# A change to a kernel

A Trainium2 kernel in Tile for eight cores. Each change is traced through the code before it is run; then its result is given, and at the end why.

## The inputs

From the reference program:

~~~python
D_MODEL = 2048
BATCH = 1
SEQ = 256
DEPTH = 1
HEAD_DIM = 128
N_HEADS = D_MODEL // HEAD_DIM
H_A = N_HEADS // 2
H_B = N_HEADS - H_A
D_A = H_A * HEAD_DIM
D_B = H_B * HEAD_DIM
D_PROJ = 3 * D_A + 3 * D_B + H_B
DILATED_PATTERNS = ((128, 1), (512, 4), (2048, 16))
NUM_BUCKETS = 32
MAX_DISTANCE = 2048
FOX_BLOCK = 128
D_FF = ((8 * D_MODEL // 3 + 127) // 128) * 128
RMS_EPS = 1e-6
NEG_INF = -1e30
ATTN_SCALE = HEAD_DIM ** -0.5
kernel_name = "hybrid_dilated_fox_macaron"
_drawn_inputs = setup_float32
def setup_float32(seed: int = 0) -> dict:
    key = jax.random.key(0)
    ks = jax.random.split(key, 17)
    f32 = jnp.float32
    def gain(k, shape):
        return (1.0 + 0.02 * jax.random.normal(k, shape)).astype(f32)
    x = jax.random.normal(ks[0], (BATCH, SEQ, D_MODEL), f32)
    ffn1_norm = gain(ks[1], (DEPTH, D_MODEL))
    ffn1_w_in = jax.random.normal(ks[2], (DEPTH, D_MODEL, 2 * D_FF), f32) * D_MODEL ** -0.5
    ffn1_w_out = jax.random.normal(ks[3], (DEPTH, D_FF, D_MODEL), f32) * D_FF ** -0.5
    mix_norm = gain(ks[4], (DEPTH, D_MODEL))
    w_in = jax.random.normal(ks[5], (DEPTH, D_MODEL, D_PROJ), f32) * D_MODEL ** -0.5
    q_norm_a = gain(ks[6], (DEPTH, HEAD_DIM))
    k_norm_a = gain(ks[7], (DEPTH, HEAD_DIM))
    q_norm_b = gain(ks[8], (DEPTH, HEAD_DIM))
    k_norm_b = gain(ks[9], (DEPTH, HEAD_DIM))
    forget_bias = (jnp.linspace(1.0, 4.0, H_B, dtype=f32)[None, :]
                   + 0.1 * jax.random.normal(ks[10], (DEPTH, H_B), f32))
    rel_bias_table = 0.5 * jax.random.normal(ks[11], (NUM_BUCKETS, H_A), f32)
    w_out = jax.random.normal(ks[12], (DEPTH, D_A + D_B, D_MODEL), f32) * (D_A + D_B) ** -0.5
    ffn2_norm = gain(ks[13], (DEPTH, D_MODEL))
    ffn2_w_in = jax.random.normal(ks[14], (DEPTH, D_MODEL, 2 * D_FF), f32) * D_MODEL ** -0.5
    ffn2_w_out = jax.random.normal(ks[15], (DEPTH, D_FF, D_MODEL), f32) * D_FF ** -0.5
    return {"x": x, "ffn1_norm": ffn1_norm, "ffn1_w_in": ffn1_w_in, "ffn1_w_out": ffn1_w_out,
            "mix_norm": mix_norm, "w_in": w_in, "q_norm_a": q_norm_a, "k_norm_a": k_norm_a,
            "q_norm_b": q_norm_b, "k_norm_b": k_norm_b, "forget_bias": forget_bias,
            "rel_bias_table": rel_bias_table, "w_out": w_out, "ffn2_norm": ffn2_norm,
            "ffn2_w_in": ffn2_w_in, "ffn2_w_out": ffn2_w_out}
def setup_float32(seed=0):
    import zlib
    import numpy as np
    out = dict(_drawn_inputs(seed))
    spreads = {}
    factors = {'ffn1_norm': 6.069,
     'mix_norm': 6.224,
     'q_norm_a': 8.0,
     'k_norm_a': 8.0,
     'q_norm_b': 8.0,
     'k_norm_b': 8.0,
     'ffn2_norm': 7.337}
    for name, (base, spread) in spreads.items():
        noise = np.random.default_rng([zlib.crc32(name.encode()), seed]).standard_normal(out[name].shape)
        drawn = base * np.exp(spread * noise) if base else spread * noise
        out[name] = __import__('jax').numpy.asarray(drawn.astype(out[name].dtype))
    for name, factor in factors.items():
        out[name] = (out[name] * factor).astype(out[name].dtype)
    return out
def setup_inputs():
    return {k: jnp.asarray(v).astype(jnp.bfloat16) for k, v in setup_float32(0).items()}
~~~

## The kernel

This version passes the check below. Lines that stand in the diff are not repeated here, as marked.

~~~python
import math
import numpy as np
import concourse.bass as bass
from concourse import mybir
BF = mybir.dt.bfloat16
FH = mybir.dt.float16
F32 = mybir.dt.float32
ACT = mybir.ActivationFunctionType
ALU = mybir.AluOpType
AX = mybir.AxisListType
D = 2048
FF = 5504
FS = FF // 8
EPS = 1e-6
NEG = -1e30
SCALE = 128 ** -0.5
GROUPS = [list(range(8))]
def input_shard_spec():
    return {}
def _bucket_table():
    d = np.arange(256)
    x = np.log(np.maximum(d.astype(np.float32), np.float32(1.0)) / np.float32(16)) / np.float32(math.log(128.0))
# ... lines 23 to 32 stand in the diff
    dist = 255 - u
    ok = (dist >= 0) & (dist < 256)
    dd = np.clip(dist, 0, 255)
    cnt = (dd <= 128).astype(np.int64) + (dd % 4 == 0) + (dd % 16 == 0)
    live = ok & (cnt > 0)
    t[0, :, 0:384] = np.where(live, np.log(np.maximum(cnt, 1)), NEG)[None]
    t[1, :, 0:384] = np.where(ok, 0.0, NEG)[None]
    for b in range(32):
        t[0, b, 384:768] = live & (bucket[dd] == b)
    t[1, :, 768:772] = 1.0
    return c, t
def kernel(tc, ins, outs):
    nc = tc.nc
    out = outs[0]
    cdat, tdat = _consts()
    cst_d = nc.inline_tensor(cdat, name="cst")
    typ_d = nc.inline_tensor(tdat, name="typ")
    skew_d = nc.dram_tensor("skew", (2, 128 * 384 + 512), F32, kind="Internal")
    ET = mybir.EngineType
    with tc.sbuf_pool(name="wpool", bufs=1) as wp, tc.sbuf_pool(name="work", bufs=1) as wk, \
            tc.psum_pool(name="ps", bufs=8) as pp, \
            tc.manual_schedule(engines={ET.PE, ET.Activation, ET.DVE, ET.Pool, ET.SP}):
        nc.scalar.preload_act_table_set("silu_and_others")
        pid = nc.sync.partition_id()
        typ = pid // 4
        hp = pid % 4
# ... lines 59 to 94 stand in the diff
                    for gu in range(2):
# ... lines 96 to 173 stand in the diff
            inc = cc.remote_dma_broadcast_einops(dst[:], src[:], remote_sem=s, **kw)
            cc.wait_inc(s, inc, acquire=[dst[:]])
        def norm_send(cc, xns, g, dst):
            n = len(xns)
            ss = wk.tile([128, n], F32, name="ss", tag=f"ss{n}", bufs=2)
            for i, xn in enumerate(xns):
                sq = wk.tile([128, 256], F32, name="sq", tag="sqrow")
                nc.scalar.activation(sq[:], xn, ACT.Square, accum_out=ss[:, i:i + 1])
            yield
            pm = psum()
            nc.tensor.matmul(pm[:, 0:n], blk, ss[:], start=True, stop=True)
            rs = wk.tile([128, n], F32, name="rs", tag=f"rs{n}", bufs=2)
            nc.vector.tensor_scalar(rs[:], pm[:, 0:n], EPS, None, ALU.add)
            nc.gpsimd.tensor_tensor(rs[:], rs[:], mhalf[:, 0:n], ALU.pow)
            hhs = []
            for i, xn in enumerate(xns):
                hh = wk.tile([128, 256], FH, name="hh", bufs=2)
                nc.vector.scalar_tensor_tensor(hh[:], xn, rs[:, i:i + 1], g[:], ALU.mult, ALU.mult)
                hhs.append(hh)
            yield
            pt = psum(FH)
            for i, hh in enumerate(hhs):
                for fh in range(2):
                    nc.tensor.transpose(pt[:, (i * 2 + fh) * 128:(i * 2 + fh + 1) * 128],
                                        hh[:, fh * 128:(fh + 1) * 128], idh[:])
            sd = wk.tile([128, n * 256], FH, name="sd", tag=f"sd{n}")
            for i in range(n):
                nc.vector.tensor_copy(
                    sd[:, i * 256:(i + 1) * 256].rearrange("p (c h t) -> p h t c", c=8, h=2),
                    pt[:, i * 256:(i + 1) * 256].rearrange("p (h t c) -> p h t c", h=2, c=8))
            bcast(cc, dst, sd, repeat="R p f -> S p R f")
            yield
        def reduce(rcv, idn, xprev, dst):
            ps = psum()
            for r in range(8):
                nc.tensor.matmul(ps[:, 0:256], idn[:], rcv[:, r, :], start=(r == 0), stop=(r == 7))
            nc.vector.tensor_tensor(dst, ps[:, 0:256], xprev, ALU.add)
        def chain(cc, rcv, idn, xprev, dst, g, ag):
            reduce(rcv, idn, xprev, dst)
            yield from norm_send(cc, [dst], g, ag)
        evn = [0]
        def evac(dst, src):
            evn[0] += 1
            if evn[0] % 2:
                nc.scalar.copy(dst, src)
            else:
                nc.vector.tensor_copy(dst, src)
        def swig(hid, j0, nj, ts, gate, up):
            nt = ts.stop - ts.start
            sg = wk.tile([128, nj, nt], F32, name="sg", tag="sg", bufs=2)
            nc.scalar.activation(sg[:], gate, ACT.Silu)
            nc.vector.tensor_tensor(hid[:, j0:j0 + nj, ts], sg[:], up, ALU.mult)
        def tail(hid, ts, ps_t):
            sg = wk.tile([48, 128], F32, name="sgt", tag="sgt")
            up = wk.tile([48, 128], F32, name="upt", tag="upt")
# ... lines 229 to 240 stand in the diff
                if i == len(cols) - 1:
                    if g < 2:
                        swig(hid, g * 2, 2, ts, b0[:, 0:256].rearrange("p (j t) -> p j t", j=2),
                             b0[:, 256:512].rearrange("p (j t) -> p j t", j=2))
                    else:
                        swig(hid, 4, 1, ts, b0[:, 0:128].unsqueeze(1), b0[:, 128:256].unsqueeze(1))
                        tail(hid, ts, b0[:, 256:384])
                yield
        def in_group_wide(w, g, rhs, hid):
            bs = [psum(), psum()]
            for k in range(16):
                for gu in range(2):
                    for a in range(2):
                        nc.tensor.matmul(bs[gu][:, a * 256:(a + 1) * 256],
                                         w[:, k, gu, g * 256 + a * 128:g * 256 + a * 128 + 128], rhs(k),
                                         start=(k == 0 and a == 0), stop=(k == 15), skip_group_check=True)
            swig(hid, g * 2, 2, slice(0, 256), bs[0][:].rearrange("p (j t) -> p j t", j=2),
                 bs[1][:].rearrange("p (j t) -> p j t", j=2))
        def partial(cc, lhs, w, nj, dst):
            snd = wk.tile([128, D], BF, name="snd", bufs=2)
            for n in range(4):
                ps = psum()
                for j in range(nj):
                    nc.tensor.matmul(ps[:], lhs(j), w[:, j, n * 512:(n + 1) * 512],
                                     start=(j == 0), stop=(j == nj - 1))
                evac(snd[:, n * 512:(n + 1) * 512], ps[:])
                if n == 3:
                    bcast(cc, dst, snd, rearrange="R (S t) (c f) -> S (t c) R f", sizes={"t": 16, "f": 256})
                yield
        def drain(g):
            for _ in g:
                pass
        def go(g, n=1):
            for _ in range(n):
                next(g, None)
        x1 = [wp.tile([128, 256], F32, name=f"x1{h}") for h in range(2)]
# ... lines 277 to 352 stand in the diff
                for i in range(2):
                    nc.vector.scalar_tensor_tensor(
                        qkT[h][:, 2 * i:2 * i + 2, :].rearrange("p a b -> p (a b)"),
# ... lines 356 to 374 stand in the diff
                for i in range(2):
# ... lines 376 to 385 stand in the diff
                nm = wk.tile([128, 2], F32, name="nm")
                nc.vector.tensor_reduce(nm[:], lg[:], AX.X, ALU.max, negate=True)
                pr = wk.tile([128, 2, nk], BF, name="pr", tag=f"pr{h}")
                den = wk.tile([128, 2], F32, name="den")
# ... lines 390 to 396 stand in the diff
                    nc.vector.tensor_scalar_mul(pn[:, i, :], pr[:, i, :], den[:, i:i + 1])
                yield
                pt2 = psum(BF)
                for i in range(2):
                    for kb in range(h + 1):
                        o = (i * (h + 1) + kb) * 128
                        nc.tensor.transpose(pt2[:, o:o + 128], pn[:, i, kb * 128:(kb + 1) * 128], idb[:])
                pT = wk.tile([128, 2 * nk], BF, name="pT", tag=f"pT{h}")
                nc.vector.tensor_copy(pT[:], pt2[:, 0:2 * nk])
                yield
                po = psum()
                for i in range(2):
                    for kb in range(h + 1):
                        o = (i * (h + 1) + kb) * 128
                        nc.tensor.matmul(po[:, i * 128:(i + 1) * 128], vv[kb][:, i, :], pT[:, o:o + 128],
                                         start=(kb == 0), stop=(kb == h))
                mx = wk.tile([128, 2, 128], BF, name="mx")
                nc.scalar.copy(mx[:].rearrange("p a b -> p (a b)"), po[:, 0:256])
                yield
# ... lines 416 to 453 stand in the diff
            rc2 = [wp.tile([128, 8, 256], BF, name=f"rc2{h}", tag=f"rc0{h}") for h in range(2)]
# ... lines 455 to 478 stand in the diff
                bcast(cc, fin[h], res, repeat="R p f -> S p R f")
# ... lines 480 to 487 stand in the diff
~~~

## The check

Each version is built for the chip and then run in the instruction-level simulator with its race detector on. The run must end, and the outputs must be finite and agree with the reference within bounds. A version can fail by a data race, a semaphore race, a deadlock, NaN or inf, wrong values, a read of memory that it has not written, or a refusal by the build. The simulator fills memory that was never written with NaN and refuses most reads of bytes that still belong to an earlier tile. Tile gives a tile its slot at its first write; tiles of one tag take their slots in the order in which the code first writes them, while other ready work may be reordered; a deadlock over slots is found when the kernel is built.

## Change 1, to the kernel above

~~~diff
--- before.py
+++ after.py
@@ -23,10 +23,12 @@
     large = np.minimum(16 + (x * np.float32(16)).astype(np.int32), 31)
     return np.where(d < 16, d, large)
 def _consts():
-    c = np.zeros((128, 256), np.float32)
+    c = np.zeros((128, 512), np.float32)
     i = np.arange(128)
     c[:, 0:128] = np.eye(128)
     c[:, 128:256] = (i[:, None] // 8 == i[None, :] // 8) / D
+    c[:, 256:384] = i[:, None] <= i[None, :]
+    c[:, 384:512] = -1.0 * (i[:, None] > i[None, :])
     bucket = _bucket_table()
     t = np.zeros((2, 128, 772), np.float32)
     u = np.arange(384)
@@ -59,36 +61,41 @@
         def psum(dt=F32):
             return pp.tile([128, 512 if dt == F32 else 1024], dt, name="ps", tag="ps")
         flight = []
-        WINDOW = 4
+        WINDOW = [4]
         def wload(dst, src):
             i = nc.sync.dma_start(out=dst, in_=src)
-            if len(flight) >= WINDOW:
-                tc.add_manual_dep(i.ins, flight[-WINDOW].ins.name,
+            if len(flight) >= WINDOW[0]:
+                tc.add_manual_dep(i.ins, flight[-WINDOW[0]].ins.name,
                                   mybir.DependencyInfo(mybir.DependencyClass.Sync, mybir.DependencyReason.DATA),
                                   reason="bound the queue")
             flight.append(i)
         def sload(dst, src):
             nc.sync.dma_start(out=dst, in_=src)
-        xo = wp.tile([128, 2, 256], BF, name="xo")
+        gpid = nc.gpsimd.partition_id()
+        gtyp = gpid // 4
+        ghp = gpid % 4
         xs = ins["x"][0]
+        xf = wp.tile([128, 2, D], BF, name="xf", tag="xf")
         for h in range(2):
-            sload(xo[:, h, :], xs[bass.ds(pid * 16 + h * 128, 16), :].rearrange("t (c f) -> (t c) f", f=256))
-        cst = wp.tile([128, 256], F32, name="cst_s")
-        sload(cst[:], cst_d[:, :])
+            for c in range(2):
+                sload(xf[:, h, c * 1024:(c + 1) * 1024], xs[h * 128:(h + 1) * 128, c * 1024:(c + 1) * 1024])
+        cst = wp.tile([128, 512], F32, name="cst_s")
+        nc.scalar.dma_start(out=cst[:], in_=cst_d[:, :])
+        g1r = wp.tile([16, 128], BF, name="g1r")
+        nc.scalar.dma_start(out=g1r[:], in_=ins["ffn1_norm"][0].rearrange("(k p) -> k p", p=128))
         def own_gain(key):
             t = wp.tile([128, 256], BF, name="g_" + key)
             src = ins[key]
             sload(t[:], bass.AP(src.tensor if hasattr(src, "tensor") else src, 0, [[0, 16], [256, 8], [1, 256]]))
             return t
-        g1 = own_gain("ffn1_norm")
-        wt = wp.tile([128, 16, 2, 64], BF, name="wt1")
-        wt2 = wp.tile([128, 16, 2, 64], BF, name="wt2")
-        hid1 = wp.tile([128, 6, 256], BF, name="hid1")
-        hid2 = wp.tile([128, 6, 256], BF, name="hid2")
+        wt = wp.tile([128, 16, 2, 64], BF, name="wt")
+        hid = wp.tile([128, 6, 256], BF, name="hid")
+        w = wp.tile([128, 16, 2, 688], BF, name="w")
+        wo = wp.tile([128, 6, D], BF, name="wo")
         def zero_tail(eng, t):
             eng.memset(t[32:64, 5, :], 0.0)
             eng.memset(t[64:128, 5, :], 0.0)
-        def load_win(w, key):
+        def load_win(key):
             src = ins[key][0]
             for c0, cw in ((0, 256), (256, 256), (512, 176)):
                 for kc in range(4):
@@ -96,78 +103,57 @@
                         wload(w[:, kc * 4:kc * 4 + 4, gu, c0:c0 + cw],
                               src[kc * 512:kc * 512 + 512, bass.ds(pid * FS + gu * FF + c0, cw)]
                               .rearrange("(k p) f -> p k f", p=128))
-                        yield
-        def load_wout(w, key):
+        def load_wout(key):
             src = ins[key][0]
             for n in range(4):
                 cs = slice(n * 512, (n + 1) * 512)
                 for j in (0, 3):
                     nj = 3 if j == 0 else 2
-                    wload(w[:, j:j + nj, cs], src[bass.ds(pid * FS + j * 128, nj * 128), cs]
+                    wload(wo[:, j:j + nj, cs], src[bass.ds(pid * FS + j * 128, nj * 128), cs]
                           .rearrange("(j p) f -> p j f", p=128))
-                wload(w[0:48, 5, cs], src[bass.ds(pid * FS + 640, 48), cs])
-        w1 = wp.tile([128, 16, 2, 688], BF, name="w1", tag="win")
-        lw = load_win(w1, "ffn1_w_in")
-        for _ in range(8):
-            next(lw)
-        tys = wp.tile([128, 772], F32, name="tys")
-        rel = wp.tile([32, 2], BF, name="rel")
-        fb = wp.tile([128, 1], BF, name="fb")
-        gsel = wp.tile([128, 4], BF, name="gsel")
-        for _ in lw:
-            pass
-        wo1 = wp.tile([128, 6, D], BF, name="wo1", tag="wout")
-        zero_tail(nc.vector, wo1)
-        load_wout(wo1, "ffn1_w_out")
+                wload(wo[0:48, 5, cs], src[bass.ds(pid * FS + 640, 48), cs])
+        idb = wp.tile([128, 128], BF, name="idb")
+        idh = wp.tile([128, 128], FH, name="idh")
+        ihalf = wp.tile([128, 128], BF, name="ihalf")
+        epst = wp.tile([128, 1], F32, name="epst")
+        onet = wp.tile([128, 1], F32, name="onet")
+        onesb = wp.tile([128, 512], BF, name="onesb")
+        tri = wp.tile([128, 2, 128], FH, name="tri")
+        nc.vector.memset(onesb[:], 1.0)
+        nc.vector.memset(epst[:], EPS)
+        nc.vector.memset(onet[:], 1.0)
+        mhalf = wp.tile([128, 2], F32, name="mhalf")
+        nc.gpsimd.memset(mhalf[:], -0.5)
+        zero_tail(nc.vector, hid)
+        zero_tail(nc.vector, wo)
+        blk = cst[:, 128:256]
+        wu = psum()
+        for _ in range(9):
+            nc.tensor.matmul(wu[:], onesb[:, 0:128], onesb[:], start=True, stop=True)
+        load_win("ffn1_w_in")
+        load_wout("ffn1_w_out")
+        xo = wp.tile([128, 2, 256], BF, name="xo")
+        for h in range(2):
+            sload(xo[:, h, :], xs[bass.ds(pid * 16 + h * 128, 16), :].rearrange("t (c f) -> (t c) f", f=256))
         gm = own_gain("mix_norm")
-        wq = wp.tile([128, 16, 768], BF, name="wq")
-        wf2 = wp.tile([128, 16, 2], BF, name="wf2")
-        wf = wp.tile([128, 16, 2, 64], BF, name="wf")
+        wq = wp.tile([128, 16, 770], BF, name="wq")
         wsrc = ins["w_in"][0]
         for s in range(3):
             for kc in range(4):
                 wload(wq[:, kc * 4:kc * 4 + 4, s * 256:(s + 1) * 256],
                       wsrc[kc * 512:kc * 512 + 512, bass.ds(typ * 3072 + hp * 256 + s * 1024, 256)]
                       .rearrange("(k p) f -> p k f", p=128))
-            if s == 0:
-                sload(tys[:], typ_d[bass.ds(typ, 1), :, :].rearrange("a p f -> (a p) f"))
-                sload(rel[:], ins["rel_bias_table"][:, bass.ds(hp * 2, 2)])
-                for i in range(2):
-                    sload(fb[i * 64:(i + 1) * 64, :],
-                          ins["forget_bias"][:, bass.ds(hp * 2 + i, 1)].broadcast_to([64, 1]))
-                for i, key in enumerate(("q_norm_a", "k_norm_a", "q_norm_b", "k_norm_b")):
-                    sload(gsel[:, i:i + 1], ins[key][:, :].rearrange("a p -> p a"))
-                sload(wf2[:], wsrc[:, bass.ds(hp * 2 + 6144, 2)].rearrange("(k p) f -> p k f", p=128))
+        sload(wq[:, :, 768:770], wsrc[:, bass.ds(hp * 2 + 6144, 2)].rearrange("(k p) f -> p k f", p=128))
         wm = wp.tile([128, 2, D], BF, name="wm")
         for j in range(2):
             for n in range(2):
                 wload(wm[:, j, n * 1024:(n + 1) * 1024],
                       ins["w_out"][0][bass.ds(pid * 256 + j * 128, 128), n * 1024:(n + 1) * 1024])
         g2 = own_gain("ffn2_norm")
-        idb = wp.tile([128, 128], BF, name="idb")
-        idh = wp.tile([128, 128], FH, name="idh")
-        ihalf = wp.tile([128, 128], BF, name="ihalf")
-        ones = wp.tile([128, 128], F32, name="ones")
-        epst = wp.tile([128, 1], F32, name="epst")
-        onet = wp.tile([128, 1], F32, name="onet")
-        mhalf = wp.tile([128, 2], F32, name="mhalf")
-        onesb = wp.tile([128, 128], BF, name="onesb")
-        sel = wp.tile([128, 2, 128], F32, name="sel")
-        nc.gpsimd.memset(mhalf[:], -0.5)
-        for t in (wt, wt2):
-            nc.gpsimd.memset(t[:, :, :, 48:64], 0.0)
-        zero_tail(nc.gpsimd, hid1)
-        zero_tail(nc.gpsimd, hid2)
-        nc.vector.memset(epst[:], EPS)
-        nc.vector.memset(onet[:], 1.0)
-        nc.vector.memset(ones[:], 1.0)
-        nc.vector.memset(onesb[:], 1.0)
-        blk = cst[:, 128:256]
-        ag0 = wp.tile([128, 8, 512], FH, name="ag0")
         agm = [wp.tile([128, 8, 256], FH, name=f"agm{h}", tag=f"agm{h}") for h in range(2)]
         ag2 = [wp.tile([128, 8, 256], FH, name=f"ag2{h}") for h in range(2)]
         rc = [[wp.tile([128, 8, 256], BF, name=f"rc{s}{h}", tag=f"rc{s}{h}") for h in range(2)] for s in range(2)]
-        outs_a = [ag0, *rc[0], *agm, *rc[1], *ag2]
+        outs_a = [*rc[0], *agm, *rc[1], *ag2]
         sems = {}
         def bcast(cc, dst, src, **kw):
             s = sems[id(dst)]
@@ -229,12 +215,12 @@
             nc.scalar.activation(sg[:], ps_t[0:48, :], ACT.Silu)
             nc.scalar.copy(up[:], ps_t[64:112, :])
             nc.vector.tensor_tensor(hid[0:48, 5, ts], sg[:], up[:], ALU.mult)
-        def in_group(w, wtt, g, rhs, hid, ts):
+        def in_group(g, rhs, ts):
             b0 = psum()
             if g < 2:
                 cols = [w[:, :, gu, g * 256 + a * 128:g * 256 + a * 128 + 128] for gu in range(2) for a in range(2)]
             else:
-                cols = [w[:, :, 0, 512:640], w[:, :, 1, 512:640], wtt[:].rearrange("p k a b -> p k (a b)")]
+                cols = [w[:, :, 0, 512:640], w[:, :, 1, 512:640], wt[:].rearrange("p k a b -> p k (a b)")]
             for i, wv in enumerate(cols):
                 for k in range(16):
                     nc.tensor.matmul(b0[:, i * 128:(i + 1) * 128], wv[:, k], rhs(k), start=(k == 0), stop=(k == 15))
@@ -277,76 +263,126 @@
         x2 = [wp.tile([128, 256], F32, name=f"x2{h}") for h in range(2)]
         with tc.collective(replica_groups=GROUPS, shared_outs=[t[:] for t in outs_a], sems=len(outs_a)) as cc:
             sems.update({id(t): s for t, s in zip(outs_a, cc.sems)})
+            nc.vector.tensor_copy(idb[:], cst[:, 0:128])
             nc.vector.tensor_copy(idh[:], cst[:, 0:128])
-            drain(norm_send(cc, [xo[:, 0, :], xo[:, 1, :]], g1, ag0))
-            nc.vector.tensor_copy(idb[:], cst[:, 0:128])
+            hT = wp.tile([128, 16, 256], FH, name="hT")
+            gT = wp.tile([128, 16], F32, name="gT")
+            ptg = psum(BF)
+            nc.tensor.transpose(ptg[:, 0:16], g1r[:], idb[0:16, 0:16])
+            nc.scalar.copy(gT[:], ptg[:, 0:16])
+            dgs = []
+            for h in range(2):
+                s2 = wk.tile([128, 2], F32, name="s2", bufs=2)
+                j0 = wk.tile([128, 1024], F32, name="j0", tag="snd", bufs=2)
+                j1 = wk.tile([128, 1024], F32, name="j1", tag="snd", bufs=2)
+                nc.scalar.activation(j0[:], xf[:, h, 0:1024], ACT.Square, accum_out=s2[:, 0:1])
+                nc.vector.tensor_tensor_reduce(j1[:], xf[:, h, 1024:2048], xf[:, h, 1024:2048], 1.0, 0.0,
+                                               ALU.mult, ALU.add, s2[:, 1:2])
+                rs = wk.tile([128, 1], F32, name="rsx", bufs=2)
+                nc.vector.tensor_scalar(rs[:], s2[:, 0:1], s2[:, 1:2], 1.0 / D, ALU.add, ALU.mult)
+                nc.vector.tensor_scalar(rs[:], rs[:], EPS, None, ALU.add)
+                nc.gpsimd.tensor_tensor(rs[:], rs[:], mhalf[:, 0:1], ALU.pow)
+                dg = wk.tile([128, 128], FH, name="dg", bufs=2)
+                dgs.append((rs, dg))
+            for h in range(2):
+                rs, dg = dgs[h]
+                nc.vector.tensor_scalar(dg[:], cst[:, 0:128], rs[:], None, ALU.mult)
+                for kk in range(4):
+                    px = psum()
+                    for k in range(4):
+                        kf = kk * 4 + k
+                        nc.tensor.matmul(px[:, k * 128:(k + 1) * 128], xf[:, h, kf * 128:(kf + 1) * 128], dg[:],
+                                         start=True, stop=True)
+                    dst = hT[:, kk * 4:kk * 4 + 4, h * 128:(h + 1) * 128]
+                    if kk % 2 == 0:
+                        nc.vector.tensor_tensor(dst, px[:].rearrange("p (k t) -> p k t", k=4),
+                                                gT[:, kk * 4:kk * 4 + 4].unsqueeze(2).to_broadcast([128, 4, 128]),
+                                                ALU.mult)
+                    else:
+                        for k in range(4):
+                            nc.scalar.activation(dst[:, k, :], px[:, k * 128:(k + 1) * 128], ACT.Copy,
+                                                 scale=gT[:, kk * 4 + k:kk * 4 + k + 1])
+            tys = wp.tile([128, 772], F32, name="tys")
+            rel = wp.tile([32, 2], BF, name="rel")
+            fb = wp.tile([128, 2], BF, name="fb")
+            gsel = wp.tile([128, 4], BF, name="gsel")
+            nc.gpsimd.dma_start(out=tys[:], in_=typ_d[bass.ds(gtyp, 1), :, :].rearrange("a p f -> (a p) f"))
+            nc.gpsimd.dma_start(out=rel[:], in_=ins["rel_bias_table"][:, bass.ds(ghp * 2, 2)])
+            nc.gpsimd.dma_start(out=fb[:], in_=ins["forget_bias"][:, bass.ds(ghp * 2, 2)].broadcast_to([128, 2]))
+            for i, key in enumerate(("q_norm_a", "k_norm_a", "q_norm_b", "k_norm_b")):
+                nc.gpsimd.dma_start(out=gsel[:, i:i + 1], in_=ins[key][:, :].rearrange("a p -> p a"))
+            nc.gpsimd.memset(wt[:, :, :, 48:64], 0.0)
+            in_group_wide(w, 0, lambda k: hT[:, k, :], hid)
+            for gu in range(2):
+                nc.gpsimd.tensor_copy(wt[:, :, gu, 0:48], w[:, :, gu, 640:688])
             nc.vector.tensor_scalar_mul(ihalf[:], cst[:, 0:128], 0.5)
+            nc.vector.tensor_copy(tri[:].rearrange("p a b -> p (a b)"), cst[:, 256:512])
+            flag = tys[:, 768:769]
+            oh = wp.tile([32, 384], BF, name="oh")
+            nc.vector.tensor_copy(oh[:], tys[0:32, 384:768])
+            bias = wp.tile([128, 2, 256], F32, name="bias")
             for i in range(2):
-                nc.vector.tensor_copy(sel[:, i, :], cst[:, i * 64:i * 64 + 1].to_broadcast([128, 128]))
-            a0 = ag0[:].rearrange("p r (h k t) -> p h r k t", h=2, k=16)
-            in_group_wide(w1, 0, lambda k: a0[:, :, :, k, :], hid1)
-            for gu in range(2):
-                nc.gpsimd.tensor_copy(wt[:, :, gu, 0:48], w1[:, :, gu, 640:688])
-            in_group_wide(w1, 1, lambda k: a0[:, :, :, k, :], hid1)
+                pb = psum()
+                nc.tensor.matmul(pb[:, 0:384], rel[:, i:i + 1].to_broadcast([32, 128]), oh[:], start=True, stop=True)
+                row = wk.tile([128, 384], F32, name="row", tag="sqrow", bufs=2)
+                nc.vector.tensor_tensor(row[:], pb[:, 0:384], tys[:, 0:384], ALU.add)
+                nc.gpsimd.dma_start(out=skew_d[i:i + 1, 0:128 * 384].rearrange("a (p f) -> (a p) f", p=128), in_=row[:])
+            for i in range(2):
+                nc.gpsimd.dma_start(
+                    out=bias[:, i, :],
+                    in_=skew_d[i:i + 1, 127:127 + 128 * 383].rearrange("a (p f) -> (a p) f", p=128)[:, 0:256])
+            gq = wp.tile([128, 2], F32, name="gq")
+            nc.vector.tensor_tensor(gq[:], gsel[:, 2:4], gsel[:, 0:2], ALU.subtract)
+            nc.vector.scalar_tensor_tensor(gq[:], gq[:], flag, gsel[:, 0:2], ALU.mult, ALU.add)
+            nc.vector.tensor_scalar_mul(gq[:, 0:1], gq[:, 0:1], SCALE)
+            in_group_wide(w, 1, lambda k: hT[:, k, :], hid)
             th = [slice(0, 128), slice(128, 256)]
-            drain(in_group(w1, wt, 2, lambda k: a0[:, 0, :, k, :], hid1, th[0]))
-            drain(partial(cc, lambda j: hid1[:, j, th[0]], wo1, 6, rc[0][0]))
-            drain(in_group(w1, wt, 2, lambda k: a0[:, 1, :, k, :], hid1, th[1]))
+            drain(in_group(2, lambda k: hT[:, k, th[0]], th[0]))
+            drain(partial(cc, lambda j: hid[:, j, th[0]], wo, 6, rc[0][0]))
+            WINDOW[0] = 3
+            load_win("ffn2_w_in")
+            g2B = in_group(2, lambda k: hT[:, k, th[1]], th[1])
+            outB = partial(cc, lambda j: hid[:, j, th[1]], wo, 6, rc[0][1])
+            chA = chain(cc, rc[0][0], ihalf, xo[:, 0, :], x1[0][:], gm, agm[0])
+            drain(g2B)
             nc.scalar.preload_act_table_set("natural_log_exp_and_others")
-            w2 = wp.tile([128, 16, 2, 688], BF, name="w2", tag="win")
-            drain(load_win(w2, "ffn2_w_in"))
-            outB = partial(cc, lambda j: hid1[:, j, th[1]], wo1, 6, rc[0][1])
-            chA = chain(cc, rc[0][0], ihalf, xo[:, 0, :], x1[0][:], gm, agm[0])
-            go(outB)
             go(chA)
             go(outB)
             go(chA)
             go(outB)
             go(chA)
-            go(outB)
-            wo2 = wp.tile([128, 6, D], BF, name="wo2", tag="wout")
-            zero_tail(nc.gpsimd, wo2)
-            load_wout(wo2, "ffn2_w_out")
-            for i in range(2):
-                nc.gpsimd.tensor_copy(wf[:, :, i, :], wf2[:, :, i:i + 1].to_broadcast([128, 16, 64]))
-            oh = wp.tile([32, 384], BF, name="oh")
-            nc.gpsimd.tensor_copy(oh[:], tys[0:32, 384:768])
-            bias = wp.tile([128, 2, 256], F32, name="bias")
-            for i in range(2):
-                pb = psum()
-                nc.tensor.matmul(pb[:, 0:384], rel[:, i:i + 1].to_broadcast([32, 128]), oh[:], start=True, stop=True)
-                row = wk.tile([128, 384], F32, name="row", tag="sqrow")
-                nc.vector.tensor_tensor(row[:], pb[:, 0:384], tys[:, 0:384], ALU.add)
-                nc.scalar.dma_start(out=skew_d[i:i + 1, 0:128 * 384].rearrange("a (p f) -> (a p) f", p=128), in_=row[:])
-                nc.scalar.dma_start(
-                    out=bias[:, i, :],
-                    in_=skew_d[i:i + 1, 127:127 + 128 * 383].rearrange("a (p f) -> (a p) f", p=128)[:, 0:256])
-            flag = tys[:, 768:769]
-            gq = wp.tile([128, 2], F32, name="gq")
-            nc.vector.tensor_tensor(gq[:], gsel[:, 2:4], gsel[:, 0:2], ALU.subtract)
-            nc.vector.scalar_tensor_tensor(gq[:], gq[:], flag, gsel[:, 0:2], ALU.mult, ALU.add)
-            nc.vector.tensor_scalar_mul(gq[:, 0:1], gq[:, 0:1], SCALE)
+            drain(outB)
+            load_wout("ffn2_w_out")
             qkT = [wp.tile([128, 4, 128], FH, name=f"qkT{h}") for h in range(2)]
             vv = [wp.tile([128, 2, 128], BF, name=f"vv{h}") for h in range(2)]
-            ncs = wp.tile([128, 256], F32, name="ncs")
+            nl = [wp.tile([128, 2, 2], FH, name=f"nl{h}") for h in range(2)]
+            amc = wp.tile([128, 2, 16, 128], FH, name="amc", tag="xf")
             pqv = {}
             def qkv(h):
                 am = agm[h][:].rearrange("p r (k t) -> p r k t", k=16)
+                for q in range(2):
+                    nc.gpsimd.tensor_copy(
+                        amc[:, h, q * 8:q * 8 + 8, :].rearrange("p k (r t) -> p k r t", r=8),
+                        am[:, :, q * 8:q * 8 + 8, :].rearrange("p r k t -> p k r t"))
                 pq, pv = psum(), psum()
                 pqv[h] = (pq, pv)
-                for i in range(7):
-                    o = pq[:, i * 128:(i + 1) * 128] if i < 4 else pv[:, (i - 4) * 128:(i - 3) * 128]
+                for i in range(4):
                     for k in range(16):
-                        wl = wq[:, k, i * 128:(i + 1) * 128] if i < 6 else wf[:, k].rearrange("p a b -> p (a b)")
-                        nc.tensor.matmul(o, wl, am[:, :, k, :], start=(k == 0), stop=(k == 15))
+                        nc.tensor.matmul(pq[:, i * 128:(i + 1) * 128], wq[:, k, i * 128:(i + 1) * 128],
+                                         am[:, :, k, :], start=(k == 0), stop=(k == 15))
                     yield
+                for k in range(16):
+                    nc.tensor.matmul(pv[:, 0:258], amc[:, h, k, :], wq[:, k, 512:770], start=(k == 0), stop=(k == 15))
+                    if k == 7:
+                        yield
+                yield
             def attn(cc, h, dst):
                 pq, pv = pqv[h]
                 sq = wk.tile([128, 512], BF, name="sqq")
                 nc.scalar.activation(sq[:], pq[:], ACT.Square)
                 yield
                 pss = psum()
-                nc.tensor.matmul(pss[:], onesb[:], sq[:], start=True, stop=True)
+                nc.tensor.matmul(pss[:], onesb[:, 0:128], sq[:], start=True, stop=True)
                 r4 = wk.tile([128, 512], F32, name="r4")
                 nc.scalar.activation(r4[:], pss[:], ACT.Ln, bias=epst[:], scale=1.0 / 128)
                 nc.scalar.activation(r4[:], r4[:], ACT.Exp, scale=-0.5)
@@ -356,19 +392,18 @@
                         pq[:, i * 256:(i + 1) * 256], gq[:, i:i + 1], r4[:, i * 256:(i + 1) * 256],
                         ALU.mult, ALU.mult)
                 yield
-                z = wk.tile([128, 128], F32, name="z")
-                e = wk.tile([128, 128], F32, name="e")
-                nc.vector.tensor_scalar(z[:], pv[:, 256:384], fb[:], None, ALU.add)
+                z = wk.tile([128, 2], F32, name="z")
+                e = wk.tile([128, 2], F32, name="e")
+                nc.vector.tensor_tensor(z[:], pv[:, 256:258], fb[:], ALU.add)
                 nc.scalar.activation(e[:], z[:], ACT.Abs)
                 nc.scalar.activation(e[:], e[:], ACT.Exp, scale=-1.0)
                 nc.scalar.activation(e[:], e[:], ACT.Ln, bias=onet[:])
                 nc.vector.tensor_scalar(z[:], z[:], -1.0, 0.0, ALU.mult, ALU.max)
                 nc.vector.tensor_tensor(z[:], z[:], e[:], ALU.add)
                 nc.vector.tensor_scalar(z[:], z[:], flag, None, ALU.mult)
-                nc.vector.tensor_tensor_scan(ncs[:, h * 128:(h + 1) * 128], ones[:], z[:],
-                                             0.0 if h == 0 else ncs[:, 127:128], ALU.mult, ALU.add)
-                vt = wk.tile([128, 256], BF, name="vt")
-                nc.scalar.copy(vt[:], pv[:, 0:256])
+                nc.vector.tensor_copy(nl[h][:, 0, :], z[:])
+                nc.vector.tensor_tensor(nl[h][:, 1, :], z[:], nl[h][:, 0, :], ALU.subtract)
+                nc.scalar.copy(vv[h][:].rearrange("p a b -> p (a b)"), pv[:, 0:256])
                 yield
                 nk = 128 * (h + 1)
                 pl = psum()
@@ -376,10 +411,9 @@
                     for kb in range(h + 1):
                         o = pl[:, i * nk + kb * 128:i * nk + kb * 128 + 128]
                         nc.tensor.matmul(o, qkT[h][:, i, :], qkT[kb][:, 2 + i, :], start=True, stop=False)
-                        nc.tensor.matmul(o, sel[:, i, :], ncs[:, kb * 128:(kb + 1) * 128], start=False, stop=True)
-                ptv = psum(BF)
-                for i in range(2):
-                    nc.tensor.transpose(ptv[:, i * 128:(i + 1) * 128], vt[:, i * 128:(i + 1) * 128], idb[:])
+                        for a in range(2):
+                            nc.tensor.matmul(o, nl[kb][:, a, i:i + 1].to_broadcast([128, 128]),
+                                             tri[:, h - kb, :], start=False, stop=(a == 1))
                 lg = wk.tile([128, 2, nk], F32, name="lg", tag=f"lg{h}")
                 nc.vector.tensor_tensor(lg[:], pl[:, 0:2 * nk].rearrange("p (a b) -> p a b", a=2),
                                         bias[:, :, 256 - nk:256], ALU.add)
@@ -390,7 +424,6 @@
                 for i in range(2):
                     nc.scalar.activation(pr[:, i, :], lg[:, i, :], ACT.Exp, bias=nm[:, i:i + 1],
                                          accum_out=den[:, i:i + 1])
-                nc.scalar.copy(vv[h][:].rearrange("p a b -> p (a b)"), ptv[:, 0:256])
                 nc.vector.reciprocal(den[:], den[:])
                 pn = wk.tile([128, 2, nk], BF, name="pn", tag=f"pn{h}")
                 for i in range(2):
@@ -416,38 +449,37 @@
                 yield from partial(cc, lambda j: mx[:, j, :], wm, 2, dst)
             qA = qkv(0)
             chB = chain(cc, rc[0][1], ihalf, xo[:, 1, :], x1[1][:], gm, agm[1])
-            go(qA, 4)
             atA = attn(cc, 0, rc[1][0])
-            go(atA)
+            go(qA, 3)
             go(chB)
             go(qA)
             go(atA)
-            go(chB)
             go(qA)
             go(chB)
+            go(atA)
             go(qA)
             go(atA)
+            go(chB)
             qB = qkv(1)
+            atB = attn(cc, 1, rc[1][1])
             go(atA)
-            go(qB, 2)
+            go(qB, 1)
             go(atA)
             go(qB)
             go(atA)
             go(qB)
-            atB = attn(cc, 1, rc[1][1])
-            go(atB)
             drain(atA)
             go(qB)
             go(atB)
-            go(qB, 2)
+            go(qB)
             go(atB)
+            go(qB)
             go(atB)
             ch2A = chain(cc, rc[1][0], idb, x1[0][:], x2[0][:], g2, ag2[0])
             ch2B = chain(cc, rc[1][1], idb, x1[1][:], x2[1][:], g2, ag2[1])
             go(ch2A)
             go(atB)
             go(ch2A)
-            go(atB)
             drain(ch2A)
             drain(atB)
             nc.scalar.preload_act_table_set("silu_and_others")
@@ -455,24 +487,22 @@
             fin = [wp.tile([128, 8, 256], BF, name=f"fin{h}", tag=f"agm{h}") for h in range(2)]
             outs_b = [*rc2, *fin]
             a2 = [ag2[h][:].rearrange("p r (k t) -> p r k t", k=16) for h in range(2)]
-            g0 = in_group(w2, wt2, 0, lambda k: a2[0][:, :, k, :], hid2, th[0])
-            go(g0, 4)
+            for gu in range(2):
+                nc.vector.tensor_copy(wt[:, :, gu, 0:48], w[:, :, gu, 640:688])
+            def in2(h):
+                for g in range(3):
+                    yield from in_group(g, lambda k: a2[h][:, :, k, :], th[h])
+            iA = in2(0)
+            go(iA, 3)
             go(ch2B)
-            for gu in range(2):
-                nc.vector.tensor_copy(wt2[:, :, gu, 0:48], w2[:, :, gu, 640:688])
-            g1_ = in_group(w2, wt2, 1, lambda k: a2[0][:, :, k, :], hid2, th[0])
-            go(g1_)
+            go(iA, 2)
             go(ch2B)
-            go(g1_)
+            go(iA, 2)
             drain(ch2B)
-            drain(g1_)
+            drain(iA)
         with tc.collective(replica_groups=GROUPS, shared_outs=[t[:] for t in outs_b], sems=4) as cc:
             sems.update({id(t): s for t, s in zip(outs_b, cc.sems)})
-            drain(in_group(w2, wt2, 2, lambda k: a2[0][:, :, k, :], hid2, th[0]))
-            for g in range(2):
-                drain(in_group(w2, wt2, g, lambda k: a2[1][:, :, k, :], hid2, th[1]))
-            drain(partial(cc, lambda j: hid2[:, j, th[0]], wo2, 6, rc2[0]))
-            drain(in_group(w2, wt2, 2, lambda k: a2[1][:, :, k, :], hid2, th[1]))
+            drain(partial(cc, lambda j: hid[:, j, th[0]], wo, 6, rc2[0]))
             def finish(h):
                 res = wk.tile([128, 256], BF, name="res")
                 reduce(rc2[h], ihalf, x2[h][:], res[:])
@@ -480,8 +510,9 @@
                 nc.sync.dma_start(
                     out=out[0, h * 128:(h + 1) * 128, :].rearrange("(r t) (c f) -> (t c) r f", r=8, f=256),
                     in_=fin[h][:])
-            oB = partial(cc, lambda j: hid2[:, j, th[1]], wo2, 6, rc2[1])
-            go(oB, 2)
+            iB = in2(1)
+            go(iB, 5)
             finish(0)
-            drain(oB)
+            drain(iB)
+            drain(partial(cc, lambda j: hid[:, j, th[1]], wo, 6, rc2[1]))
             finish(1)
~~~

### Trace

1. The hunks in order.
 - `_consts`: `c` grows to 512 columns (two triangular masks).
 - Head: `WINDOW` becomes a list; x is loaded whole into `xf`; `cst` and `g1r` load on the ACT queue.
 - Tiles: one `wt`, one `hid`, one `w`, one `wo` replace the pairs. `load_win` loses its `yield` and its tile argument; `load_wout` also loses its tile argument. `tri`, a wider `onesb` and warm-up bank `wu` come in. `wq` is 770 wide, and `ag0` goes.
 - `in_group` takes `w` and `wt` from the enclosing scope.
 - Main body: a local norm of x gives `hT`, replacing the first broadcast; bias work moves to the Pool queue; the second weight load moves.
 - `qkv`/`attn`: V comes out token-major through `amc` (tag "xf"); forget sums go through `nl` and `tri`.
 - Schedule and tail: new `go` counts; `in2` runs the second FFN.

2. Constants. `c[:, 256:512]` is 256 columns, and `tri` viewed as "p (a b)" is 2*128 = 256. Row `t`, column `k`: `tri[:, 0]` is 1 for t <= k; `tri[:, 1]` is -1 for t > k. Shapes agree.

3. Local norm. Does `hT` have all its writers before the first read? For h = 0, kk = 0, 1, 2, 3 write k 0..3, 4..7, 8..11, 12..15 over tokens 0:128; h = 1 writes 128:256. Even kk goes through DVE, odd kk through ACT with `scale=gT[:, kk * 4 + k:...]`. The sum of squares takes columns 0:1024 on ACT and 1024:2048 on DVE, then `1.0 / D`, EPS, and power -0.5. `matmul(px, xf block, dg)` gives features by tokens, scaled by rs. The gain `gT` comes from `ptg[:, 0:16]`, a transpose of [16,128] against `idb[0:16, 0:16]`, and `idb` is copied from `cst` just before. The four groups in a `px` bank each use a single start/stop matmul, so bit clearing loses no partial sum. `mhalf` is memset earlier on Pool. Nothing unwritten is read.

4. Slots. `j0`/`j1` are 1024*4 = 4096 bytes under tag "snd", equal to `snd` at 2048*2. `amc` is 2*16*128*2 = 8192 bytes under "xf", equal to `xf` at 2*2048*2. `xf`'s last readers are the `px` matmuls, written long before `amc`'s first write in `qkv`. Space: paired tiles and `ag0` leave while `xf` and `hT` (8192 each) enter, so any growth is small.

5. The shared `w`. In the passing version the second load went to a new tile `w2`, and the first-layer call named `w1`. Which weights does each call now read? The written order is:
 - `in_group_wide(w, 0, ...)`, then the `wt` copies from `w[:, :, gu, 640:688]`, then `in_group_wide(w, 1, ...)`: all after `load_win("ffn1_w_in")`, so first-layer weights.
 - `drain(in_group(2, ... th[0]))`: columns 512:640 of the first layer, correct.
 - `drain(partial(... rc[0][0]))`: `hid` and `wo`, first layer.
 - `WINDOW[0] = 3`, then `load_win("ffn2_w_in")`.
 - `g2B = in_group(2, lambda k: hT[:, k, th[1]], th[1])`, later `drain(g2B)`.

6. Is `load_win` still lazy, so that its DMAs could be issued after `g2B`? The diff removes `yield`, and the body consists of three nested loops ending in `wload`. The call therefore emits 3*4*2 = 24 DMAs at once. First trip: c0 = 0, kc = 0, gu = 0 writes `w[:, 0:4, 0, 0:256]`. A middle trip: c0 = 256, kc = 2, gu = 0. The last trip: c0 = 512, kc = 3, gu = 1 writes `w[:, 12:16, 1, 512:688]`. The eight trips with c0 = 512 cover every k and both gu of columns 512:688.

7. Is `g2B` lazy? `in_group` contains `yield`, so building it emits nothing; its matmuls are emitted by `drain(g2B)`, after the 24 DMAs. There `cols = [w[:, :, 0, 512:640], w[:, :, 1, 512:640], wt...]` reads the single tile `w`. No fresh tile separates the layers, and no earlier copy of columns 512:640 exists (only 640:688 was saved into `wt`). Dependencies are taken from the order of accesses, so the matmuls wait for the ffn2 DMAs and read ffn2 columns. The ordering is sound, so no race results; the data is the wrong layer's.

8. Extent. For tokens 128:256, i = 0 and i = 1 (gate and up of block j = 4) use `ffn2_w_in`; i = 2 uses `wt`, still first-layer. So `hid[:, 4, 128:256]` holds silu(gate2)*up2 of the first norm's activations, and `outB` multiplies it by first-layer `wo`. That is 128 of 688 hidden columns on each core, about 19% of the FFN1 sum for half the tokens. With `ffn1_norm` scaled by 6.069 the FFN term is large against x, so the relative error in x1 for those tokens is of the order of half. The residual carries it to the output. All values are finite.

9. `wo` has the same hazard in form: `load_wout("ffn2_w_out")` follows `drain(outB)`, so every first-layer read of `wo` precedes it. That one closes. The second `wt` copy, ahead of `iA`, likewise follows `drain(g2B)`.

10. Could a deadlock come earlier? The SP loads of `w` wait on `in_group` th[0] and on the Pool copies into `wt`; those wait on ffn1 loads earlier on SP and on other work written before `load_win("ffn2_w_in")`. `g2B` on PE waits on SP, which waits on nothing after `g2B`: the window looks back to `flight[-3]`. No cycle appears in the printed lines.

11. Attention counts. `qA` has run 4 steps when `atA` first reads `pq`, and 6 when its third step reads `pv[:, 256:258]`. `qB` likewise has 4 and 6 at `atB`'s first and third steps. `chB` has run three times, broadcasting `agm[1]`, before `qB` begins.

12. Forget sums. For kb = h the mask gives the prefix sum. For h - kb = 1 it gives minus the suffix of block 0, which equals the full prefix less block 0's total; that offset is constant per row and softmax drops it. `nl` splits z into high and low fp16 parts. Each `o` group finishes before the next starts in its bank.

13. `hid` reuse: zero rows persist, rows 0:48 of block 5 are rewritten by `tail`, and `iB` writes th[1] after `outB` read it. This is in order.

14. Weighing: the misplaced `load_win("ffn2_w_in")` is certain on every schedule, since trace order binds the tile's contents. No build, race or hang fault showed in the printed lines. The forecast is finite but wrong values, strongest in tokens 128 to 255.

Verdict before the run: it gives wrong values (chance of passing: 4 in 100).

### Result

The version was refused by the build.

~~~text
AssertionError: In a pool, same tags must have the same bufs, align_bytes and offset, but bufs 1 != 2 or align_bytes 32 != 32 or offset None != None for sqrow
~~~

## Trying a fix

The message compares two tiles of tag `sqrow` in pool `wk`: one has 1 buffer, the other 2; align_bytes 32 and offset None agree. `sq` in `norm_send` names no count and takes the pool's 1, while the change gave `row` in the bias work `bufs=2`. Both must state one count. Giving `sq` two keeps the change's double buffering; dropping the count from `row` would also build. The other printed shared tags agree.

A second fault stands behind it, as trace steps 5 to 8 found: `load_win("ffn2_w_in")` emits its 24 writes of `w` before `drain(g2B)` emits the matmuls that read columns 512:640 for the first layer. The load must follow that drain, since both layers share `w`.

~~~diff
--- before.py
+++ after.py
@@ -164,5 +164,5 @@
             ss = wk.tile([128, n], F32, name="ss", tag=f"ss{n}", bufs=2)
             for i, xn in enumerate(xns):
-                sq = wk.tile([128, 256], F32, name="sq", tag="sqrow")
+                sq = wk.tile([128, 256], F32, name="sq", tag="sqrow", bufs=2)
                 nc.scalar.activation(sq[:], xn, ACT.Square, accum_out=ss[:, i:i + 1])
             yield
@@ -340,10 +340,10 @@
             drain(in_group(2, lambda k: hT[:, k, th[0]], th[0]))
             drain(partial(cc, lambda j: hid[:, j, th[0]], wo, 6, rc[0][0]))
-            WINDOW[0] = 3
-            load_win("ffn2_w_in")
             g2B = in_group(2, lambda k: hT[:, k, th[1]], th[1])
             outB = partial(cc, lambda j: hid[:, j, th[1]], wo, 6, rc[0][1])
             chA = chain(cc, rc[0][0], ihalf, xo[:, 0, :], x1[0][:], gm, agm[0])
             drain(g2B)
+            WINDOW[0] = 3
+            load_win("ffn2_w_in")
             nc.scalar.preload_act_table_set("natural_log_exp_and_others")
             go(chA)
~~~

Both `sqrow` tiles now ask for 2 buffers of at most 1536 bytes. The printed tiles total roughly 204 KiB per partition against about 208 KiB usable, so space is tight but likely enough. The moved load waits only for matmuls written before it, so it adds no cycle, and `g2B` reads first-layer columns. The main remaining risk is a later build refusal or race in the new local norm or Pool copies, which this early assertion hid. Chance of passing: 66 in 100.

The patched version passed the check.

The run confirms that the two hunks together satisfy the check; neither was tested alone, and nothing ran on a chip. The patch cures the refusal. The moved load keeps the writes of `w[:, :, gu, 512:640]` behind the first-layer reads in `g2B`. The forecast's "waits only for matmuls written before it" is false: the loads also wait for the Pool copies that read `w[:, :, gu, 640:688]`, and the window ties them to earlier loads.

## Why change 1 failed

Tiles of one tag in a pool must have the same bufs, align_bytes and offset; the message states this rule. Before the change neither line named `bufs`, so both took the default of `tc.sbuf_pool(name="work", bufs=1)`.

For the second fault, a tile written again before an earlier layer's read is emitted gives that read the new data. Formerly the load into `w2`, which shares the slot of `w1` by tag "win", was written after the last read of `w1`.

On a chip. The build refuses this version, so no program exists and nothing reaches a chip.

The trace in hindsight. Step 4 is the one that failed. It compared tags by size only, for "snd" and "xf", and never listed `sqrow`, although the diff itself changes `tag="sqrow"` to `tag="sqrow", bufs=2`. The "snd" tag it did check was consistent: `j0`, `j1` and `snd` all carry `bufs=2`.

Step 14's claim that no build fault showed in the printed lines was therefore false, and its ranking put a run-time fault ahead of one met at build.

Steps 5 to 8 found a second fault in the code. The patched version moves that load below `drain(g2B)` and passes. No run had the early load without the tag conflict, so its wrong values remain a reading of the code, and step 8's size of the error is an estimate.

To carry over. When a change adds a tile to a tag, or alters `bufs`, align_bytes or offset on a tagged tile, find every other tile of that tag in the same pool, untouched helpers included, and compare all three, with the pool's default filled in where a line names no `bufs`.
